# A change to a kernel

A Trainium2 kernel in Tile. Each change is traced through the code before it is run; then its result is given, and at the end why.

## The inputs

From the reference program:

~~~python
D_MODEL = 1024
BATCH = 1
SEQ = 1024
DEPTH = 1
NSA_HEADS = 8
NSA_GROUPS = 2
NSA_HPG = NSA_HEADS // NSA_GROUPS
NSA_DH = 64
CMP_STRIDE = 16
CMP_LEN = 2 * CMP_STRIDE
CMP_HIDDEN = 128
SEL_BLOCK = 64
SEL_TOPK = 16
WINDOW = 512
NSA_QBLOCK = 64
FORCE_BONUS = 1e4
RET_HEADS = 8
RET_DK = 64
RET_DV = 64
RET_CHUNK = 128
ROPE_BASE = 10000.0
D_FF = 2816
EPS = 1e-6
NEG = -1e30
NSA_QW = NSA_HEADS * NSA_DH
NSA_KVW = NSA_GROUPS * NSA_DH
RET_QW = RET_HEADS * RET_DK
RET_VW = RET_HEADS * RET_DV
IN_WIDTHS = [NSA_QW, NSA_KVW, NSA_KVW, NSA_KVW, NSA_KVW, NSA_KVW, NSA_KVW, 3 * NSA_HEADS,
             RET_QW, RET_QW, RET_VW, RET_VW, D_MODEL, D_MODEL]
IN_W = sum(IN_WIDTHS)
kernel_name = "hybrid_nsa_retention_macaron_adaln"
_drawn_inputs = setup_inputs
def setup_inputs(seed: int = 0) -> dict:
    key = jax.random.key(seed)
    ks = jax.random.split(key, 26)
    f32 = jnp.float32
    L, D = DEPTH, D_MODEL
    def nrm(k, shape, s):
        return jax.random.normal(k, shape, f32) * s
    return {
        "x": nrm(ks[0], (BATCH, SEQ, D), 1.0),
        "c": nrm(ks[1], (BATCH, D), 1.0),
        "ada_w": nrm(ks[2], (L, D, 9 * D), D ** -0.5),
        "ada_b": nrm(ks[3], (L, 9 * D), 0.01),
        "norm1_w": 1.0 + nrm(ks[4], (L, D), 0.02),
        "ffn1_w_in": nrm(ks[5], (L, D, 2 * D_FF), D ** -0.5),
        "ffn1_w_out": nrm(ks[6], (L, D_FF, D), D_FF ** -0.5),
        "norm2_w": 1.0 + nrm(ks[7], (L, D), 0.02),
        "w_in": nrm(ks[8], (L, D, IN_W), D ** -0.5),
        "cmp_k_pe": nrm(ks[9], (L, CMP_LEN, NSA_DH), 0.1),
        "cmp_k_w1": nrm(ks[10], (L, CMP_LEN * NSA_DH, CMP_HIDDEN), (CMP_LEN * NSA_DH) ** -0.5),
        "cmp_k_w2": nrm(ks[11], (L, CMP_HIDDEN, NSA_DH), CMP_HIDDEN ** -0.5),
        "cmp_v_pe": nrm(ks[12], (L, CMP_LEN, NSA_DH), 0.1),
        "cmp_v_w1": nrm(ks[13], (L, CMP_LEN * NSA_DH, CMP_HIDDEN), (CMP_LEN * NSA_DH) ** -0.5),
        "cmp_v_w2": nrm(ks[14], (L, CMP_HIDDEN, NSA_DH), CMP_HIDDEN ** -0.5),
        "ret_norm_w": 1.0 + nrm(ks[15], (L, RET_VW), 0.02),
        "w_nsa_up": nrm(ks[16], (L, NSA_QW, D), NSA_QW ** -0.5),
        "w_ret_up": nrm(ks[17], (L, RET_VW, D), RET_VW ** -0.5),
        "w_out": nrm(ks[18], (L, D, D), D ** -0.5),
        "norm3_w": 1.0 + nrm(ks[19], (L, D), 0.02),
        "ffn2_w_in": nrm(ks[20], (L, D, 2 * D_FF), D ** -0.5),
        "ffn2_w_out": nrm(ks[21], (L, D_FF, D), D_FF ** -0.5),
        "final_norm_w": 1.0 + nrm(ks[22], (D,), 0.02),
    }
def setup_inputs(seed=0):
    import zlib
    import numpy as np
    out = dict(_drawn_inputs(seed))
    spreads = {}
    factors = {'ada_b': 4.023,
     'norm1_w': 6.464,
     'norm2_w': 5.112,
     'cmp_k_pe': 75.323,
     'cmp_v_pe': 43.816,
     'ret_norm_w': 25.144,
     'norm3_w': 23.668,
     'final_norm_w': 22.243}
    for name, (base, spread) in spreads.items():
        noise = np.random.default_rng([zlib.crc32(name.encode()), seed]).standard_normal(out[name].shape)
        drawn = base * np.exp(spread * noise) if base else spread * noise
        out[name] = __import__('jax').numpy.asarray(drawn.astype(out[name].dtype))
    for name, factor in factors.items():
        out[name] = (out[name] * factor).astype(out[name].dtype)
    return out
~~~

## The kernel

This version passes the check below. Parts that the changes do not touch are left out, as marked.

~~~python
import math
from contextlib import ExitStack
import numpy as np
import concourse.bass as bass
import concourse.tile as tile
from concourse import mybir
F32 = mybir.dt.float32
F32R = mybir.dt.float32r
AF = mybir.ActivationFunctionType
ALU = mybir.AluOpType
AX = mybir.AxisListType
PSUM = bass.MemoryType.PSUM
DRAM = bass.MemoryType.DRAM
P = 128
T = 1024
D = 1024
KD = D // P
NT = T // P
H2 = 512
F = 2816
NF = F // P
# ... lines 22 to 27 stand in the diff
NL = 2
LATE = 3
FILL = ((7, 6, 5, 3, 1), (5, 3), (5, 3), (7, 6, 5, 4))
SL = 300
PL = 1
X1, X2 = 2, 4
NPT = 3
def drain(*gens):
    for g in gens:
        for _ in g:
            pass
def weave(main, fill, n):
    for _ in main:
        for _ in range(n):
            next(fill, None)
def f32(ap):
    return ap.bitcast(F32)
class Layer:
    def __init__(self, ctx, tc, ins, out):
        self.ctx, self.tc, self.nc, self.I, self.out = ctx, tc, tc.nc, ins, out
    def setup(self):
        nc, I = self.nc, self.I
        const = self.ctx.enter_context(self.tc.tile_pool(name="const", bufs=1))
# ... lines 51 to 60 stand in the diff
        nc.vector.memset(self.eps, EPS)
        self.cols = const.tile([P, 104], F32, name="cols")
# ... lines 63 to 82 stand in the diff
        w = pool.tile([P, KD, 2 * P], F32, name="ada_w", bufs=4)
        aw = self.I["ada_w"][0].rearrange("(k p) n -> p k n", p=P)
        nc.sync.dma_start(w, aw[:, :, D + 2 * e * P:D + 2 * (e + 1) * P])
        yield
        acc = pool.tile([P, 2 * P], F32, name="ada_acc0", bufs=2)
        for k in range(KD):
# ... lines 89 to 93 left out
        pm = ps.tile([P, H2], F32, name="pm")
# ... lines 95 to 100 left out
    def shift(self, pool):
        nc = self.nc
        acc = None
        for k in range(0, KD, 2):
            w = pool.tile([P, 2, D], F32, name="ada_w", bufs=4)
            nc.sync.dma_start(w, self.I["ada_w"][0].rearrange("(k p) n -> p k n", p=P)[:, k:k + 2, 0:D])
# ... lines 107 to 113 left out
    def ada(self, j, pool, ps):
        nc = self.nc
        acc = pool.tile([P, D], F32, name="ada_acc", bufs=1)
        for k in range(KD):
            w = self.W.tile([P, D], F32, name="raw", bufs=self.wr)
            nc.sync.dma_start(w, self.I["ada_w"][0, k * P:(k + 1) * P, j * D:(j + 1) * D])
# ... lines 120 to 124 left out
        pm = ps.tile([P, H2], F32, name="po")
# ... lines 126 to 138 left out
    def load_x(self, pool, ps, hf, state, xb, junk):
        nc = self.nc
        sq = pool.tile([P, 4], F32, name="x_sq", bufs=2)
        state["x", hf] = sq
        xs = []
        for t in range(4 * hf, 4 * hf + 4):
            x = xb[:, t - 4 * hf, :]
            nc.sync.dma_start(x, self.I["x"][0, t * P:(t + 1) * P, :])
            xs.append(x)
        yield
        for t, x in enumerate(xs, 4 * hf):
            nc.scalar.activation(junk, x.rearrange("p (a b) -> p a b", a=2), AF.Square, accum_out=sq[:, t - 4 * hf:t - 4 * hf + 1])
            for g in range(2):
                p = ps.tile([P, 4, P], F32, name="po")
                for i in range(4):
                    nc.tensor.transpose(p[:, i, :], x[:, (4 * g + i) * P:(4 * g + i + 1) * P], self.ident)
                eng = nc.scalar.copy if g or hf else nc.vector.tensor_copy
                eng(self.hAll[:, 4 * g:4 * g + 4, t * P:(t + 1) * P], p)
    def squares(self, d, hf, pool, state):
        nc = self.nc
        h = self.hT[d][:, hf * H2:(hf + 1) * H2]
        if d == 0:
            state[hf] = pool.tile([P, H2], F32, name="sqacc", bufs=2)
            nc.scalar.activation(state[hf], h, AF.Square)
        else:
# ... lines 164 to 175 stand in the diff
        r = pool.tile([P, 4], F32, name="rstd", bufs=2)
# ... lines 177 to 190 stand in the diff
            nc.tensor.matmul(bc[:, j * P:(j + 1) * P], self.ones, dg, start=True, stop=True)
        return bc
    def norm_u(self, i, hf, u, d, bc, shift=True, pool_lo=2):
        nc = self.nc
# ... lines 195 to 201 stand in the diff
            (nc.vector if hf or d % 2 else nc.gpsimd).tensor_sub(ul, t, f32(uh))
            return
        b = self.mod[:, 24 * i + d:24 * i + d + 1]
        nc.scalar.activation(uh, t, AF.Identity, bias=b)
        if d % pool_lo:
            nc.vector.scalar_tensor_tensor(ul, t, b, f32(uh), op0=ALU.add, op1=ALU.subtract)
        else:
            t2 = self.tmp.tile([P, H2], F32, name="tg", bufs=2)
            nc.gpsimd.tensor_scalar(t2, t, b, 1.0, op0=ALU.add, op1=ALU.mult)
            nc.gpsimd.tensor_sub(ul, t2, f32(uh))
    def split(self, raw, shape):
        nc = self.nc
        hi = self.W.tile(shape, F32R, name="wh", bufs=self.wb)
        lo = self.W.tile(shape, F32R, name="wl", bufs=self.wb)
        with self.tc.high_priority():
            nc.scalar.copy(hi, raw)
# ... lines 218 to 224 left out
    def weights(self, src, shape):
        raw = self.W.tile(shape, F32, name="raw", bufs=self.wr)
        i = self.nc.sync.dma_start(raw, src)
        if self.after is not None:
            self.tc.add_manual_dep(i.ins if hasattr(i, "ins") else i, self.after, mybir.DependencyInfo(
                mybir.DependencyClass.Sync, mybir.DependencyReason.DATA), reason="order")
        return self.split(raw, shape)
    def mm3(self, ps, pairs):
        nc = self.nc
        n = len(pairs)
        for k, ((wh, wl), (mh, ml)) in enumerate(pairs):
            for q, (a, b) in enumerate(((wh, mh), (wh, ml), (wl, mh))):
# ... lines 237 to 243 stand in the diff
        C = 2
        def load(f):
            return [self.weights(wi[:, :, o + f * P:o + (f + 1) * P], [P, KD, P]) for o in (0, F)]
        def load_out(f):
            raw = self.W.tile([P, D], F32, name="raw", bufs=self.wr)
            nc.sync.dma_start(raw, w_out[0, f * P:(f + 1) * P, :])
            wo = (pool.tile([P, D], F32R, name="woh", bufs=2), pool.tile([P, D], F32R, name="wol", bufs=2))
            nc.scalar.copy(wo[0], raw)
            nc.vector.tensor_sub(wo[1], raw, f32(wo[0]))
            return wo
        def gated(pp, hf, gh, gl, bias=None):
            s = slice(hf * H2, (hf + 1) * H2)
            sa = self.tmp.tile([P, H2], F32, name="t1", bufs=2)
            g = self.tmp.tile([P, H2], F32, name="t2", bufs=2)
# ... lines 258 to 263 left out
            nc.scalar.copy(gh[:, s], g)
            nc.vector.tensor_sub(gl[:, s], g, f32(gh[:, s]))
        def hidden():
            return (pool.tile([P, T], F32R, name="gh", bufs=2), pool.tile([P, T], F32R, name="gl", bufs=2))
        for c in range(NF // C):
            gs, wos = [], []
            fs = range(c * C, (c + 1) * C)
            if c == 0 and first is not None:
                next(first)
                ws = []
                for f in fs:
                    ws.append(load(f))
                    next(first)
                pps = [self.psA.tile([P, 2, H2], F32, name="s") for f in fs]
                pps = [[pp[:, x, :] for x in range(2)] for pp in pps]
                for d in range(KD):
                    next(first)
                    for pp, wab in zip(pps, ws):
# ... lines 282 to 285 left out
                next(first)
                p1 = [self.psO.tile([P, H2], F32, name="po") for x in range(2)]
                for p, w in zip(p1, ws[0]):
                    self.mm_u(p, w, u, 1)
                bhl = next(first)
                hp = self.tc.high_priority()
                hp.__enter__()
                pb = self.psO.tile([P, 4, P], F32, name="po")
                for x, w in enumerate(ws[0] + ws[1]):
                    for q in range(2):
# ... lines 296 to 306 stand in the diff
                next(first)
                pool = pool()
                for x, (f, pp) in enumerate(zip(fs, pps)):
                    gs.append(hidden())
                    gated(pp, 0, *gs[-1], bias[:, 2 * x:2 * x + 2])
                p2 = self.psA.tile([P, 2, H2], F32, name="s")
                for x in range(2):
                    self.mm_u(p2[:, x, :], ws[1][x], u, 1)
# ... lines 315 to 317 left out
                drain(first)
            else:
                for f in fs:
                    wab = load(f)
                    wos.append(load_out(f))
                    gs.append(hidden())
                    for hf in range(2):
                        pp = self.psA.tile([P, 2, H2], F32, name="s")
                        for x in range(2):
                            self.mm_u(pp[:, x, :], wab[x], u, hf)
                        gated([pp[:, 0, :], pp[:, 1, :]], hf, *gs[-1])
            if side:
                side.pop(0)()
            for hf in range(2):
                s = slice(hf * H2, (hf + 1) * H2)
                for d in range(KD):
                    po = self.psO.tile([P, H2], F32, name="po")
                    e = slice(d * P, (d + 1) * P)
                    self.mm3(po, [((wh[:, e], wl[:, e]), (gh[:, s], gl[:, s])) for (wh, wl), (gh, gl) in zip(wos, gs)])
# ... lines 337 to 342 stand in the diff
    def projT(self, c0, u, evac):
        w = self.weights(self.w_in[:, :, c0:c0 + P], [P, KD, P])
        for hf in range(2):
            po = self.psP.tile([P, H2], F32, name="po")
            with self.tc.high_priority(-self.lag):
                self.mm_u(po, w, u, hf)
            evac(hf, po)
            yield
    def projN(self, parts, u, evac, kg):
        nc = self.nc
        n = sum(b - a for a, b in parts)
        ws = []
        for k0 in range(0, KD, kg):
            kn = min(kg, KD - k0)
            raw = self.W.tile([P, kn, n], F32, name="raw", bufs=self.wr)
            o = 0
            for a, b in parts:
                nc.sync.dma_start(raw[:, :, o:o + b - a], self.w_in[:, k0:k0 + kn, a:b])
                o += b - a
            hi, lo = self.split(raw, [P, kn, n])
            ws += [(hi[:, k, :], lo[:, k, :]) for k in range(kn)]
        for t in range(NT):
            hf, o = divmod(t, 4)
            e = slice(o * P, (o + 1) * P)
            po = self.psO.tile([P, H2], F32, name="po")
            self.mm3(po[:, :n], [((u[hf][0][:, k, e], u[hf][1][:, k, e]), ws[k]) for k in range(KD)])
            evac(t, po[:, :n])
            yield
    def compress(self, u, keep, pool):
# ... lines 372 to 376 left out
        for b, (c0, n) in enumerate(((512, "k"), (640, "v"))):
            kst = pool.tile([P, 2, T], F32, name="kst", bufs=2)
            def evac(hf, po):
                t0 = hf * H2
                for g in range(2):
                    r = slice(64 * g, 64 * g + 64)
                    nc.scalar.copy(kst[0:64, g, t0:t0 + H2], po[r, :])
                    s = 1 - hf
                    nc.vector.tensor_copy(kst[64:128, g, t0 - 1 + s:t0 - 1 + H2], po[r, s:])
            yield from self.projT(c0, u, evac)
            w1 = pool.tile([P, 16, P], F32, name="w1", bufs=2)
# ... lines 388 to 394 stand in the diff
            peT = pool.tile([P, 16], F32, name="peT", bufs=2)
            nc.vector.tensor_copy(peT, pp[:, 0:16])
            pb = self.psO.tile([P, H2], F32, name="po")
            for o in range(16):
                nc.tensor.matmul(pb[:, 0:1], w1[:, o, :], peT[:, o:o + 1], start=o == 0, stop=o == 15)
            yield
            bias = pool.tile([P, 1], F32, name="peb", bufs=2)
            nc.vector.tensor_copy(bias, pb[:, 0:1])
            ph = self.psO.tile([P, H2], F32, name="po")
# ... lines 404 to 410 left out
            yield
            pc = self.psO.tile([P, H2], F32, name="po")
            if b == 0:
                nc.tensor.matmul(pc[0:64, 0:P], w2, hid.rearrange("p g n -> p (g n)"), start=True, stop=True)
                for g in range(2):
                    s = pc[0:64, 64 * g:64 * g + 64]
                    nc.scalar.copy(self.kch[0:64, g, :], s)
                    nc.scalar.copy(self.kch[64:128, g, :], s)
                    nc.vector.tensor_sub(self.kcl[64 * g:64 * g + 64, :], s, f32(self.kch[0:64, g, :]))
            else:
# ... lines 421 to 423 left out
                for g in range(2):
                    s = pc[0:64, 64 * g:64 * g + 64]
                    for r in range(2):
                        q = slice(64 * r, 64 * r + 64)
                        nc.scalar.copy(self.v2c[q, r, g, 0:64], s)
                        nc.vector.tensor_sub(self.v2c[q, r, g, 64:128], s, f32(self.v2c[0:64, 0, g, 0:64]))
    def ret_consts(self, pool):
        nc, I = self.nc, self.I
        self.rc = {}
        for n, shape in (("cos", [P, NT, 64]), ("sin", [P, NT, 64]), ("dec", [P, 4, 2, P]), ("qdec", [P, 4, P]),
                         ("kdec", [P, 8]), ("cdec", [P, 4])):
            t = pool.tile(shape, F32, name="rc_" + n)
            nc.sync.dma_start(t, I["k_" + n])
            self.rc[n] = t
        t = pool.tile([P, H2], F32, name="rc_w")
        nc.sync.dma_start(t, I["ret_norm_w"][0].partition_broadcast(P))
        self.rc["w"] = t
    def ret_proj(self, r, u, pool):
# ... lines 442 to 444 left out
        def rot(dst, name):
            def evac(t, po):
                p4 = po.rearrange("p (h x) -> p h x", h=4)
                t1 = self.tmp.tile([P, 4, 64], F32, name="t1", bufs=2)
                t2 = self.tmp.tile([P, 4, 64], F32, name="t2", bufs=2)
                nc.vector.tensor_mul(t1, p4, rc["cos"][:, t, None, :].to_broadcast([P, 4, 64]))
# ... lines 451 to 453 left out
                nc.gpsimd.tensor_add(dst[t], t1, t2)
# ... lines 455 to 458 left out
        def ev_v(t, po):
            v[t] = pool.tile([P, 4, 64], F32, name="rv", bufs=9)
            nc.scalar.copy(v[t].rearrange("p h x -> p (h x)"), po)
# ... lines 462 to 465 left out
        def steps():
            yield from self.projN([(1304 + c, 1304 + c + 256)], u, rot(q, "rq"), 4)
            yield from self.projN([(1816 + c, 1816 + c + 256)], u, rot(k, "rk"), 4)
            yield from self.projN([(2328 + c, 2328 + c + 256)], u, ev_v, 4)
            yield from self.projN([(2840 + c, 2840 + c + 256)], u, ev_g, 4)
        return (q, k, kd, v, gt), steps()
    def ret_core(self, r, data, pool):
        nc, rc = self.nc, self.rc
        q, k, kd, v, gt = data
        state = pool.tile([P, 2, 64], F32, name="state", bufs=2)
        var = pool.tile([P, NT, 4], F32, name="var", bufs=2)
        xs = []
        for c in range(NT):
            pt = self.psO.tile([P, 4, P], F32, name="po")
            for j in range(2):
                nc.tensor.transpose(pt[:, j, :], q[c][:, 2 * j:2 * j + 2, :].rearrange("p h x -> p (h x)"), self.ident)
                nc.tensor.transpose(pt[:, 2 + j, :], k[c][:, 2 * j:2 * j + 2, :].rearrange("p h x -> p (h x)"), self.ident)
            qT = pool.tile([P, 2, P], F32, name="qT", bufs=2)
            kT = pool.tile([P, 2, P], F32, name="kT", bufs=2)
            nc.vector.tensor_mul(qT, pt[:, 0:2, :], rc["qdec"][:, 2 * r:2 * r + 2, :])
            nc.scalar.copy(kT, pt[:, 2:4, :])
            pi = self.psA.tile([P, 2, H2], F32, name="s")
# ... lines 488 to 493 left out
            po = self.psA.tile([P, 2, H2], F32, name="s")
            for h in range(4):
# ... lines 496 to 499 left out
                if c:
                    nc.tensor.matmul(o, qT[e, j, :], state[e, j, :], start=False, stop=True)
            if c < NT - 1:
                pu = self.psO.tile([P, 2, 64], F32, name="po")
# ... lines 504 to 506 left out
                new = pool.tile([P, 2, 64], F32, name="state", bufs=2)
                if c == 0:
                    nc.vector.tensor_copy(new, pu)
                else:
                    for j in range(2):
                        nc.vector.scalar_tensor_tensor(new[:, j, :], state[:, j, :], rc["cdec"][:, 2 * r + j:2 * r + j + 1],
                                                       pu[:, j, :], op0=ALU.mult, op1=ALU.add)
                state = new
# ... lines 515 to 521 left out
            sq = self.tmp.tile([P, 4, 64], F32, name="t1", bufs=2)
            nc.gpsimd.tensor_mul(sq, x, x)
            nc.vector.tensor_reduce(var[:, c, :], sq, axis=AX.X, op=ALU.add)
            xs.append(x)
            yield
        nc.scalar.activation(var, var, AF.Sqrt, bias=self.eps, scale=1.0 / 64)
        nc.vector.reciprocal(var, var)
        for c0 in range(0, NT, 4):
            pts = [self.psO.tile([P, 4, P], F32, name="po") for _ in range(2)]
            for i in range(4):
                c = c0 + i
# ... lines 533 to 536 left out
                for j in range(2):
                    nc.tensor.transpose(pts[j][:, i, :], xf[:, j * P:(j + 1) * P], self.ident)
            for j in range(2):
                o = self.tmp.tile([P, H2], F32, name="t2", bufs=2)
                nc.scalar.copy(o, pts[j].rearrange("p a b -> p (a b)"))
                nc.sync.dma_start(self.d_ret[2 * r + j, :, c0 * P:(c0 + 4) * P], o)
            yield
    def gates_ab(self, u, d0, d1):
        nc = self.nc
        for d in range(d0, d1):
            def evac(hf, po):
                with self.tc.high_priority():
                    o = self.tmp.tile([P, H2], F32, name="tg", bufs=2)
                    nc.scalar.copy(o, po)
                    nc.sync.dma_start(self.d_gab[d, :, hf * H2:(hf + 1) * H2], o)
            yield from self.projT(3352 + d * P, u, evac)
    def nsa_proj(self, u, pool):
        nc = self.nc
        self.Kh, self.Kl = [], []
        for b, c0 in enumerate((768, 1024)):
            kh = pool.tile([P, 2, T], F32R, name="Kh%d" % b)
            kl = pool.tile([P, T], F32R, name="Kl%d" % b)
            self.Kh.append(kh)
            self.Kl.append(kl)
            def evac(hf, po):
                s = slice(hf * H2, (hf + 1) * H2)
                for g in range(2):
                    r = slice(64 * g, 64 * g + 64)
                    nc.scalar.copy(kh[0:64, g, s], po[r, :])
                    nc.scalar.copy(kh[64:128, g, s], po[r, :])
                    nc.vector.tensor_sub(kl[r, s], po[r, :], f32(kh[r, g, s]))
            yield from self.projT(c0, u, evac)
        self.V2 = pool.tile([P, NT, 2, 2, P], F32R, name="V2")
        self.gates = pool.tile([P, NT, 24], F32, name="gates")
        def ev_v(t, po):
            pv = po[:, 0:256].rearrange("p (b g d) -> p b g d", b=2, g=2)
            nc.scalar.copy(self.V2[:, t, :, :, 0:64], pv)
            nc.vector.tensor_sub(self.V2[:, t, :, :, 64:128], pv, f32(self.V2[:, t, :, :, 0:64]))
            nc.vector.tensor_copy(self.gates[:, t, :], po[:, 256:280])
        yield from self.projN([(896, 1024), (1152, 1304)], u, ev_v, 3)
# ... lines 577 to 579 left out
    def q_proj(self, p, u, pool):
        nc = self.nc
        g = p // 2
        Q = pool.tile([P, 2, T], F32R, name="Q", bufs=2)
        self.Q[p] = Q
        def evac(hf, po):
            s = slice(hf * H2, (hf + 1) * H2)
            for j in range(2):
# ... lines 588 to 590 left out
                nc.scalar.copy(Q[hr, j, s], po[r, :])
                nc.vector.tensor_sub(Q[lr, j, s], po[r, :], f32(Q[hr, j, s]))
        yield from self.projT(p * P, u, evac)
    def scores(self, ps, h, b, i, k0, kn, off):
# ... lines 595 to 599 left out
        while a < off + kn:
            z = min(off + kn, (a // H2 + 1) * H2)
            ks = slice(k0 + a - off, k0 + z - off)
            kh, kl = (self.kch[:, g, ks], self.kcl[hr, ks]) if b == 2 else (self.Kh[b][:, g, ks], self.Kl[b][hr, ks])
            nc.tensor.matmul(ps[:, a:z], self.Q[h // 2][:, h % 2, e], kh, start=True, stop=False)
            self.last = nc.tensor.matmul(ps[:, a:z], self.Q[h // 2][hr, h % 2, e], kl, start=False, stop=True)
            a = z
# ... lines 607 to 613 stand in the diff
            g = p // 2
            for i in range(NT - 1, -1, -1):
                if p and p < 3 and i == 7:
                    qg = self.q_proj(p + 1, u, qp)
                    self.after = self.last.ins.name
                    next(qg)
                    self.after = None
                elif p and p < 3 and i == 6:
                    next(qg)
                elif i in FILL[p]:
                    next(fill, None)
                if p == 3 and i == LATE:
                    drain(fill)
                    oret, onsa = late()
                    loads = [(self.d_ret[k], oret, k) for k in range(4)] + [(self.d_on[k], onsa, k) for k in range(3)]
                if p == 3 and i <= LATE:
                    for ld in loads[:NL]:
                        self.load_split(*ld, pool.tile([P, T], F32, name="ps", bufs=4))
# ... lines 632 to 638 left out
                for j in range(2):
                    h = 2 * p + j
                    P2 = (pool.tile([P, W], F32, name="ps", bufs=4), pool.tile([P, ww], F32, name="pw", bufs=4))
                    Ps.append(P2[0])
                    Pw.append(P2[1])
                    for b, (a, k0, kn) in enumerate(zip(P2, (0, w0), (W, ww))):
                        n1 = kn if kn <= H2 else (kn // 2 + P - 1) // P * P
                        for x, (c0, c1) in enumerate(((0, n1), (n1, kn))):
                            cmp = b == 1 and c1 == kn
                            if c0 == c1 and not cmp:
                                continue
# ... lines 650 to 656 stand in the diff
                            if cmp and c1 - c0 <= H2 - 64:
                                z = c1 - c0
                                self.scores(s, h, 2, i, 0, 64, z)
                                nc.vector.tensor_tensor_reduce(out=pc[:, j, :], in0=s[:, z:z + 64],
                                                               in1=mk["mc"][:, 64 * i:64 * i + 64], scale=-0.125,
                                                               scalar=3.0e38, op0=ALU.add, op1=ALU.min,
# ... lines 663 to 678 left out
                for b in blocks:
                    n = P if b[0] == 2 else 2 * P
                    if n > room:
                        groups.append([])
                        room = H2
                    groups[-1].append((b, H2 - room, n))
                    room -= n
                ot = psO.tile([P, 2 * P], F32, name="ot")
                for gi, grp in enumerate(groups):
                    pt = psT.tile([P, H2], F32, name="pt")
                    n = grp[-1][1] + grp[-1][2]
                    for (b, kt), o, _ in grp:
                        if b == 2:
                            nc.tensor.transpose(pt[:, o:o + P], pc.rearrange("p j n -> p (j n)"), self.ident)
                        else:
                            for j in range(2):
                                a = (Ps[j][:, kt * P:(kt + 1) * P] if b == 0 else
                                     Pw[j][:, kt * P - w0:(kt + 1) * P - w0])
                                nc.tensor.transpose(pt[:, o + j * P:o + (j + 1) * P], a, self.ident)
                    hi = pool.tile([P, n], F32R, name="ph", bufs=3)
                    lo = pool.tile([P, n], F32R, name="pl", bufs=3)
                    nc.scalar.copy(hi, pt[:, :n])
                    nc.vector.tensor_sub(lo, pt[:, :n], f32(hi))
                    for bi, ((b, kt), o, _) in enumerate(grp):
                        first = gi == 0 and bi == 0
                        last = gi == len(groups) - 1 and bi == len(grp) - 1
                        for m, x in enumerate((hi, lo)):
# ... lines 706 to 709 left out
                            else:
                                nc.tensor.matmul(ot, self.V2[:, kt, b, g, :], x[:, o:o + 2 * P],
                                                 start=first and m == 0, stop=last and m == 1)
                if i % 4 == 3:
                    o32 = self.tmp.tile([P, H2], F32, name="t1", bufs=2)
                th = self.tmp.tile([64, 2 * P], F32, name="t2", bufs=2)
                nc.scalar.copy(th, ot[64:128, :])
# ... lines 717 to 719 left out
                if i % 4 == 0:
                    e = slice(i * P, (i + 4) * P)
                    if p == 3 and i < 4:
                        nc.scalar.copy(onsa[0][:, p, e], o32)
# ... lines 724 to 727 left out
    def load_split(self, src, o, k, a):
        nc = self.nc
        nc.sync.dma_start(a, src)
        nc.scalar.copy(o[0][:, k, :], a)
        nc.gpsimd.tensor_sub(o[1][:, k, :], a, f32(o[0][:, k, :]))
    def merge(self, onsa, oret, mix, pool):
        nc = self.nc
        wn = self.I["w_nsa_up"][0].rearrange("(k p) n -> p k n", p=P)
        wr = self.I["w_ret_up"][0].rearrange("(k p) n -> p k n", p=P)
        for d in range(KD):
            e = slice(d * P, (d + 1) * P)
            ws = [self.weights(w[:, :, e], [P, 4, P]) for w in (wr, wn)]
            for hf in range(2):
                s = slice(hf * H2, (hf + 1) * H2)
                ga = []
                for x, o in enumerate((oret, onsa)):
# ... lines 744 to 746 left out
                    ga.append(a)
                    po = self.psO.tile([P, H2], F32, name="po")
                    self.mm3(po, [((ws[x][0][:, k, :], ws[x][1][:, k, :]), (o[0][:, k, s], o[1][:, k, s]))
                                  for k in range(4)])
                    nc.vector.tensor_mul(a, a, po)
                m = self.tmp.tile([P, H2], F32, name="t1", bufs=2)
                nc.gpsimd.tensor_add(m, ga[0], ga[1])
# ... lines 754 to 774 stand in the diff
                for g in range(2):
                    p = ps.tile([P, 4, P], F32, name="po")
                    for i in range(4):
                        nc.tensor.transpose(p[:, i, :], self.hT[4 * g + i][:, t * P:(t + 1) * P], self.ident)
                    e = slice(g * H2, (g + 1) * H2)
                    nc.vector.scalar_tensor_tensor(o[:, e], p.rearrange("p a b -> p (a b)"), r[:, j:j + 1], w[:, e],
                                                   op0=ALU.mult, op1=ALU.mult)
                nc.sync.dma_start(self.out[0, t * P:(t + 1) * P, :], o)
    def run(self, stage=9):
        tc = self.tc
        self.setup()
        state = {}
        nc = self.nc
        self.w_in = self.I["w_in"][0].rearrange("(k p) n -> p k n", p=P)
        def pool(ctx, name, side="left"):
            return ctx.enter_context(tc.tile_pool(name=name, bufs=1, side=side, reuse_waits="tile"))
        def psum(ctx, name, bufs):
            return ctx.enter_context(tc.tile_pool(name=name, bufs=bufs, space=PSUM, reuse_waits="tile"))
# ... lines 793 to 795 left out
        self.d_h = dram.tile([KD, P, T], F32, name="d_h")
        self.d_gab = dram.tile([2 * KD, P, T], F32, name="d_gab")
        self.d_ret = dram.tile([4, P, T], F32, name="d_ret")
        self.d_on = dram.tile([4, P, T], F32, name="d_on")
        self.sub = nc.vector
        self.after = None
        self.lag = 0
        self.tmp = pool(ctx, "tmp")
# ... lines 804 to 811 stand in the diff
            self.psO = self.psP = psum(c_ps, "psO", 4)
        self.psA = psum(c_ps, "psA", 2)
        self.open_W(4)
        u = []
        c_h = ExitStack()
        self.hAll = pool(c_h, "hT1", "right").tile([P, KD, T], F32, name="hT")
        self.hT = [self.hAll[:, d, :] for d in range(KD)]
        c_m = ExitStack()
        self.normp = pool(c_m, "norm1", "right")
        work = []
        def open_work():
            work.append(pool(c_m, "ffn1", "right"))
            return work[0]
        def first():
            c1, c2 = ExitStack(), ExitStack()
# ... lines 827 to 833 stand in the diff
            x0 = self.load_x(sp, po, 0, state, xb[0], self.hAll[:, 0:2, H2:])
            x1 = self.load_x(sp, po, 1, state, xb[1],
                             xb[0][:, 0, :].rearrange("p (a b) -> p a b", a=2))
            next(x0)
            next(pairs[0])
# ... lines 839 to 845 stand in the diff
            yield
            next(pairs[2])
            next(pairs[3])
            next(x1)
            self.sub = nc.vector
            yield
            for d in range(KD):
                if d % 2 == 0:
                    drain(pairs[d // 2])
# ... lines 855 to 861 stand in the diff
            u.append(half(1))
            for d in range(KD):
                self.norm_u(0, 1, u, d, bcs[1], False)
            c1.close()
            self.psO = self.psP = psum(c_ps, "psO", 4)
            yield
            acc = self.shift(sp)
            bhl = self.normp.tile([P, KD, 2], F32R, name="bhl")
            with tc.high_priority():
                pm = self.psO.tile([P, H2], F32, name="po")
# ... lines 872 to 875 left out
                nc.vector.tensor_sub(bhl[:, :, 1], self.mod[:, 0:8], f32(bhl[:, :, 0]))
            yield bhl
            c2.close()
            yield
            for hf in range(2):
                for d in range(KD):
# ... lines 882 to 896 stand in the diff
        c_h.close()
        c_n = ExitStack()
        keep = pool(c_n, "nsa_keep", "right")
        self.valid = keep.tile([P, 1], F32, name="valid")
        nc.sync.dma_start(self.valid, self.I["k_valid"])
        with ExitStack() as c1:
            rp = pool(c1, "ret", "right")
            self.ret_consts(rp)
            for r in range(2):
                data, steps = self.ret_proj(r, u, rp)
                drain(steps)
                fill = self.gates_ab(u, 4 * r, 4 * r + 4)
                weave(self.ret_core(r, data, rp), fill, 1)
                drain(fill)
        kv = pool(c_n, "kv", "right")
        with ExitStack() as c1:
            fill = self.nsa_proj(u, kv)
            weave(self.compress(u, keep, pool(c1, "cmp", "right")), fill, 1)
            drain(fill)
# ... lines 916 to 920 left out
        psS, psT, psO = psum(c_a, "psS", NS), psum(c_a, "psT", NPT), psum(c_a, "psOT", 1)
        qp = pool(c_n, "q", "right")
        self.Q = {}
        for p in range(2):
            drain(self.q_proj(p, u, qp))
# ... lines 926 to 928 left out
        def late():
            t = [big.tile([P, 4, T], F32R, name="u%d%s" % (hf, x)) for hf in range(2) for x in "hl"]
            return t[2:], t[:2]
        oret, onsa = self.attention(u, pool(c_a, "att", "right"), qp, psS, psT, psO, fill, late)
        self.lag = 0
        self.sub = nc.vector
        e = slice(H2, T)
        a = self.W.tile([P, H2], F32, name="raw", bufs=self.wr)
        nc.sync.dma_start(a, self.d_on[3, :, e])
        nc.scalar.copy(onsa[0][:, 3, e], a)
# ... lines 939 to 942 left out
        c_h, c_x, c_m = ExitStack(), ExitStack(), ExitStack()
        self.hAll = pool(c_h, "hT2", "right").tile([P, KD, T], F32, name="hT")
        self.hT = [self.hAll[:, d, :] for d in range(KD)]
        mp = pool(c_x, "mix", "right")
        mix = [tuple(mp.tile([P, KD, H2], F32R, name="m%d%s" % (hf, x)) for x in "hl") for hf in range(2)]
        with ExitStack() as c1:
# ... lines 949 to 963 stand in the diff
        self.open_W(4)
        c_m = ExitStack()
        self.normp = pool(c_m, "norm3", "right")
        state = {}
        with ExitStack() as c1:
            self.ffn(2, self.I["ffn2_w_in"], self.I["ffn2_w_out"], u, pool(c1, "ffn2", "right"), state)
        self.finish(self.W, self.psO, state)
        for c in (c_m, c_h, self.c_w, c_ps):
            c.close()
_INS = ["x", "c", "ada_w", "ada_b", "norm1_w", "ffn1_w_in", "ffn1_w_out", "norm2_w", "w_in",
        "cmp_k_pe", "cmp_k_w1", "cmp_k_w2", "cmp_v_pe", "cmp_v_w1", "cmp_v_w2", "ret_norm_w",
        "w_nsa_up", "w_ret_up", "w_out", "norm3_w", "ffn2_w_in", "ffn2_w_out", "final_norm_w"]
def constants():
    f = np.float32
    p = np.arange(P)
    pos = np.arange(T, dtype=f)
    inv = f(10000.0) ** (-np.arange(32, dtype=f) / f(32))
    ang = pos[:, None] * inv[None, :]
    cos, sin = np.cos(ang).astype(f), np.sin(ang).astype(f)
    tok = lambda a: np.ascontiguousarray(a.reshape(NT, P, -1).transpose(1, 0, 2))
    lg = np.log(1.0 - 2.0 ** (-5.0 - np.arange(8, dtype=np.float64)))
    dec = np.where(p[None, :] >= p[:, None], np.exp(-lg[:, None, None] * (p[:, None] + 1.0)), 0.0) / 8
    head = lambda pr: 2 * pr + (p // 64)
    qdec = np.stack([np.exp(lg[head(j)][:, None] * (p[None, :] + 1.0)) for j in range(4)], 1)
    kdec = np.exp(lg[None, :] * (127.0 - p[:, None])) / 8
    cdec = np.stack([np.exp(lg[head(j)] * 128.0) for j in range(4)], 1)
    neg = f(-1e30)
    tri = np.where(p[None, :] <= p[:, None], f(0), neg)
    far = np.where(p[None, :] > p[:, None], f(0), neg)
    z = np.zeros((P, P), f)
    n = np.arange(64)
    t = np.arange(T)
    mc = np.where((16 * n[None, :] + 31 <= t[:, None]) & (n[None, :] < 63), f(0), neg)
    return {
        "k_ident": np.eye(P, dtype=f),
# ... lines 999 to 1005 stand in the diff
    import concourse.bacc as bacc
    from concourse.bass_utils import run_bass_kernel_spmd
    nc = bacc.Bacc("TRN2", target_bir_lowering=False, num_devices=1)
    arrays = {n: np.ascontiguousarray(inputs[n]) for n in _INS}
    arrays.update(constants())
    args = {n: nc.dram_tensor(n, a.shape, mybir.dt.from_np(a.dtype), kind="ExternalInput").ap()
            for n, a in arrays.items()}
    out = nc.dram_tensor("out_0_dram", (1, T, D), F32, kind="ExternalOutput").ap()
# ... lines 1014 to 1017 left out
~~~

## The check

Each version is built for the chip and then run in the instruction-level simulator with its race detector on. The run must end, and the outputs must be finite and agree with the reference within bounds. A version can fail by a data race, a semaphore race, a deadlock, NaN or inf, wrong values, a read of memory that it has not written, or a refusal by the build. The simulator fills memory that was never written with NaN and refuses most reads of bytes that still belong to an earlier tile. Tile gives a tile its slot at its first write; tiles of one tag take their slots in the order in which the code first writes them, while other ready work may be reordered; a deadlock over slots is found when the kernel is built.

## Change 1, to the kernel above

~~~diff
--- before.py
+++ after.py
@@ -22,6 +22,8 @@
 EPS = 1e-6
 LAG = 500
 NS = 3
+TD = 1
+PD = 1
 SUBP = 1
 PN = 0
 PB = ((0, 1), (1, 1), (0, 2), (1, 2))
@@ -51,10 +53,6 @@
         self.const = const
         self.ident = const.tile([P, P], F32, name="ident")
         nc.sync.dma_start(self.ident, I["k_ident"])
-        rows = const.tile([88, P], F32, name="rows")
-        nc.scalar.dma_start(rows[80:88, :], I["c"].rearrange("o (j p) -> (o j) p", p=P))
-        nc.scalar.dma_start(rows[0:72, :], I["ada_b"].rearrange("o (j p) -> (o j) p", p=P))
-        nc.scalar.dma_start(rows[72:80, :], I["norm1_w"].rearrange("o (j p) -> (o j) p", p=P))
         self.ones = const.tile([P, P], F32, name="ones")
         nc.vector.memset(self.ones, 1.0)
         self.eps = const.tile([P, 1], F32, name="eps")
@@ -63,20 +61,23 @@
         self.silu_c = const.tile([P, KD], F32, name="silu_c")
         self.mod = const.tile([P, 72], F32, name="mod")
         self.ab = const.tile([P, 9, KD], F32, name="ab")
-        self.rows = rows
-    def columns(self, ps):
-        nc = self.nc
+    def columns(self, pool, ps):
+        nc, I = self.nc, self.I
+        rows = pool.tile([88, P], F32, name="rows")
+        nc.scalar.dma_start(rows[80:88, :], I["c"].rearrange("o (j p) -> (o j) p", p=P))
+        nc.scalar.dma_start(rows[0:72, :], I["ada_b"].rearrange("o (j p) -> (o j) p", p=P))
+        nc.scalar.dma_start(rows[72:80, :], I["norm1_w"].rearrange("o (j p) -> (o j) p", p=P))
         pt = ps.tile([P, H2], F32, name="po")
-        nc.tensor.transpose(pt[:, :88], self.rows, self.ident[:88, :88])
+        nc.tensor.transpose(pt[:, :88], rows, self.ident[:88, :88])
         nc.vector.tensor_copy(self.cols[:, :88], pt[:, :88])
         nc.scalar.activation(self.silu_c, self.cols[:, 80:88], AF.Silu)
     def more_columns(self, ps):
         nc = self.nc
-        rows = self.tmp.tile([16, P], F32, name="rows2", bufs=1)
+        rows = self.tmp.tile([P, P], F32, name="t1", bufs=2)
         for i, n in enumerate(("norm2_w", "norm3_w")):
             nc.sync.dma_start(rows[8 * i:8 * i + 8, :], self.I[n].rearrange("o (j p) -> (o j) p", p=P))
         pt = ps.tile([P, H2], F32, name="po")
-        nc.tensor.transpose(pt[:, :16], rows, self.ident[:16, :16])
+        nc.tensor.transpose(pt[:, :16], rows[:16, :], self.ident[:16, :16])
         nc.vector.tensor_copy(self.cols[:, 80:96], pt[:, :16])
     def scale_pair(self, e, pool, ps):
         nc = self.nc
@@ -164,12 +165,11 @@
             q = self.tmp.tile([P, H2], F32, name="t1", bufs=2)
             nc.scalar.activation(q, h, AF.Square)
             (nc.vector if d == KD - 1 else nc.gpsimd).tensor_add(state[hf], state[hf], q)
-    def rstd_cols(self, hf, pool, ps, state):
+    def rstd_cols(self, hf, pool, sums, state):
         nc = self.nc
         if ("x", hf) in state:
             sums = state.pop(("x", hf))
         else:
-            sums = ps.tile([P, H2], F32, name="po")
             for i in range(4):
                 nc.tensor.matmul(sums[:, i:i + 1], state[hf][:, i * P:(i + 1) * P], self.ones[:, 0:1],
                                  start=True, stop=True)
@@ -177,14 +177,16 @@
         nc.scalar.activation(r, sums[:, 0:4], AF.Sqrt, bias=self.eps, scale=1.0 / D)
         nc.vector.reciprocal(r, r)
         return r
-    def norm(self, i, hf, u, pool, ps, state):
-        bc = self.norm_bc(hf, pool, ps, state)
+    def norm(self, i, hf, u, pool, state):
+        ps = self.psA.tile([P, 2, H2], F32, name="s")
+        bc = self.norm_bc(hf, pool, ps[:, 0, :], ps[:, 1, :], state)
+        u.append(self.half(hf))
         for d in range(KD):
+            yield
             self.norm_u(i, hf, u, d, bc)
-    def norm_bc(self, hf, pool, ps, state, tag="po"):
-        nc = self.nc
-        r = self.rstd_cols(hf, pool, ps, state)
-        bc = ps.tile([P, H2], F32, name=tag)
+    def norm_bc(self, hf, pool, sums, bc, state):
+        nc = self.nc
+        r = self.rstd_cols(hf, pool, sums, state)
         for j in range(4):
             dg = pool.tile([P, P], F32, name="diag", bufs=2)
             nc.vector.tensor_scalar(dg, self.ident, r[:, j:j + 1], None, op0=ALU.mult)
@@ -195,7 +197,7 @@
         s = slice(hf * H2, (hf + 1) * H2)
         a = self.ab[:, 3 * i + 1, d:d + 1]
         uh, ul = u[hf][0][:, d, :], u[hf][1][:, d, :]
-        t = self.tmp.tile([P, H2], F32, name="t%d" % (1 + d % 2), bufs=2)
+        t = self.tmp.tile([P, H2], F32, name="tn", bufs=2)
         nc.vector.scalar_tensor_tensor(t, self.hT[d][:, s], a, bc, op0=ALU.mult, op1=ALU.mult)
         if not shift:
             nc.scalar.copy(uh, t)
@@ -237,7 +239,7 @@
                 nc.tensor.matmul(ps, a, b, start=k == 0 and q == 0, stop=k == n - 1 and q == 2)
     def mm_u(self, ps, w, u, hf):
         self.mm3(ps, [((w[0][:, k, :], w[1][:, k, :]), (u[hf][0][:, k, :], u[hf][1][:, k, :])) for k in range(KD)])
-    def ffn(self, i, w_in, w_out, u, pool, state, side=(), first=None):
+    def ffn(self, i, w_in, w_out, u, pool, state, side=(), first=None, then=iter(())):
         nc = self.nc
         wi = w_in[0].rearrange("(k p) n -> p k n", p=P)
         side = list(side)
@@ -296,11 +298,11 @@
                         for k in range(KD):
                             nc.tensor.matmul(pb[0:2, x, :], bhl[:, k, :], w[q][:, k, :],
                                              start=q == 0 and k == 0, stop=q == 1 and k == KD - 1)
-                rows = self.normp.tile([2, 4, P], F32, name="bias_rows")
-                nc.scalar.copy(rows, pb[0:2])
+                rows = self.tmp.tile([P, 4, P], F32, name="t1", bufs=2)
+                nc.scalar.copy(rows[0:2], pb[0:2])
                 pt = self.psO.tile([P, 4, P], F32, name="po")
                 for x in range(4):
-                    nc.tensor.transpose(pt[:, x, 0:2], rows[:, x, :], self.ident[:2, :2])
+                    nc.tensor.transpose(pt[:, x, 0:2], rows[0:2, x, :], self.ident[:2, :2])
                 bias = self.normp.tile([P, 4], F32, name="bias")
                 nc.vector.tensor_reduce(bias, pt[:, :, 0:2], axis=AX.X, op=ALU.add)
                 hp.__exit__(None, None, None)
@@ -337,6 +339,8 @@
                     self.residual(i, d, hf, po)
                     if c == NF // C - 1:
                         self.squares(d, hf, self.normp, state)
+                        if hf == 1 and d >= TD:
+                            next(then, None)
     def residual(self, i, d, hf, po):
         h = self.hT[d][:, hf * H2:(hf + 1) * H2]
         self.nc.vector.scalar_tensor_tensor(h, po, self.ab[:, 3 * i + 2, d:d + 1], h, op0=ALU.mult, op1=ALU.add)
@@ -388,7 +392,7 @@
             nc.sync.dma_start(w1, self.I["cmp_%s_w1" % n][0].rearrange("(o p) n -> p o n", p=P))
             w2 = pool.tile([P, 64], F32, name="w2", bufs=2)
             nc.sync.dma_start(w2, self.I["cmp_%s_w2" % n][0])
-            pe = pool.tile([16, P], F32, name="pe", bufs=2)
+            pe = pool.tile([16, P], F32, name="pe", bufs=1)
             nc.sync.dma_start(pe, self.I["cmp_%s_pe" % n][0].rearrange("(o s) d -> o (s d)", s=2))
             pp = self.psO.tile([P, H2], F32, name="po")
             nc.tensor.transpose(pp[:, 0:16], pe, self.ident[:16, :16])
@@ -607,7 +611,7 @@
     def attention(self, u, pool, qp, psS, psT, psO, fill, late):
         nc = self.nc
         mk = {}
-        for n, w in (("ms", T), ("mw", 640), ("mc", H2)):
+        for n, w in (("mw", 6 * P), ("mc", H2)):
             mk[n] = pool.tile([P, w], F32, name=n)
             nc.sync.dma_start(mk[n], self.I["k_" + n])
         for p in range(4):
@@ -650,7 +654,8 @@
                             s = psS.tile([P, H2], F32, name="s")
                             if c0 < c1:
                                 self.scores(s, h, b, i, k0 + c0, c1 - c0, 0)
-                                m = mk["ms"][:, T - kn + c0:T - kn + c1] if b == 0 else mk["mw"][:, 640 - kn + c0:640 - kn + c1]
+                                m0 = 6 * P - (c1 - c0) if c1 == kn else P if b == 0 else 0
+                                m = mk["mw"][:, m0:m0 + c1 - c0]
                                 nc.vector.tensor_tensor_reduce(out=a[:, c0:c1], in0=s[:, :c1 - c0], in1=m, scale=-0.125,
                                                                scalar=3.0e38, op0=ALU.add, op1=ALU.min,
                                                                accum_out=mx[:, j, 1 + b + 2 * x:2 + b + 2 * x])
@@ -754,21 +759,26 @@
                 nc.scalar.copy(mix[hf][0][:, d, :], m)
                 nc.vector.tensor_sub(mix[hf][1][:, d, :], m, f32(mix[hf][0][:, d, :]))
             self.tc.keep_in_program_order(nc.sync.dma_start(self.hT[d], self.d_h[d]))
-    def project_out(self, mix, state):
+    def project_out(self, mix, state, then):
         w = self.I["w_out"][0].rearrange("(k p) n -> p k n", p=P)
-        for d in range(KD):
-            ws = self.weights(w[:, :, d * P:(d + 1) * P], [P, KD, P])
-            for hf in range(2):
-                po = self.psO.tile([P, H2], F32, name="po")
-                self.mm_u(po, ws, mix, hf)
-                self.residual(1, d, hf, po)
-                self.squares(d, hf, self.normp, state)
+        order = [(d, hf) for d in range(KD - 2) for hf in range(2)] + [(d, hf) for hf in range(2) for d in range(KD - 2, KD)]
+        ws = {}
+        for d, hf in order:
+            if hf == 0:
+                ws[d] = self.weights(w[:, :, d * P:(d + 1) * P], [P, KD, P])
+            po = self.psO.tile([P, H2], F32, name="po")
+            self.mm_u(po, ws[d], mix, hf)
+            self.residual(1, d, hf, po)
+            self.squares(d, hf, self.normp, state)
+            if d >= KD - 2 and hf == 1:
+                for _ in range(PD):
+                    next(then, None)
     def finish(self, pool, ps, state):
         nc = self.nc
         w = pool.tile([P, D], F32, name="raw", bufs=self.wr)
         nc.sync.dma_start(w, self.I["final_norm_w"].partition_broadcast(P))
         for hf in range(2):
-            r = self.rstd_cols(hf, pool, ps, state)
+            r = self.rstd_cols(hf, pool, self.psA.tile([P, 2, H2], F32, name="s")[:, 0, :], state)
             for j in range(4):
                 t = 4 * hf + j
                 o = pool.tile([P, D], F32, name="raw", bufs=self.wr)
@@ -804,8 +814,7 @@
         big = pool(ctx, "big")
         def half(hf):
             return tuple(big.tile([P, KD, H2], F32R, name="u%d%s" % (hf, x)) for x in "hl")
-        def halves():
-            return [half(hf) for hf in range(2)]
+        self.half = half
         c_ps = ExitStack()
         def open_psum():
             self.psA = psum(c_ps, "psA", 2)
@@ -827,7 +836,7 @@
             ps = psum(c1, "ps0", 1)
             po = psum(c1, "ps1", 2)
             sp = pool(c2, "start", "right")
-            self.columns(po)
+            self.columns(sp, po)
             self.sub = nc.gpsimd
             pairs = [self.scale_pair(e, sp, ps) for e in range(4)]
             xb = [big.tile([P, 4, D], F32, name="u1%s" % x) for x in "hl"]
@@ -839,7 +848,7 @@
             drain(x0)
             u.append(half(0))
             bcs = [self.normp.tile([P, H2], F32, name="bcs%d" % hf) for hf in range(2)]
-            bc = self.norm_bc(0, self.normp, ps, state, "bc")
+            bc = self.norm_bc(0, self.normp, None, ps.tile([P, H2], F32, name="bc"), state)
             nc.scalar.copy(bcs[0], bc)
             yield
             next(pairs[1])
@@ -855,7 +864,7 @@
                 if d == X1:
                     drain(x1)
                 if d == X2:
-                    bc = self.norm_bc(1, self.normp, ps, state, "bc")
+                    bc = self.norm_bc(1, self.normp, None, ps.tile([P, H2], F32, name="bc"), state)
                     nc.scalar.copy(bcs[1], bc)
                 self.norm_u(0, 0, u, d, bcs[0], False)
                 yield
@@ -882,15 +891,17 @@
                     self.norm_u(0, hf, u, d, bcs[hf], True, PL)
         side = [lambda: self.more_columns(self.psO) or self.ada(2, work[0], self.psO)]
         side += [lambda j=j: self.ada(j, work[0], self.psO) for j in (4, 3, 5, 7, 6, 8)]
-        self.ffn(0, self.I["ffn1_w_in"], self.I["ffn1_w_out"], u, open_work, state, side, first())
+        u1 = []
+        then = self.norm(1, 0, u1, self.normp, state)
+        self.ffn(0, self.I["ffn1_w_in"], self.I["ffn1_w_out"], u, open_work, state, side, first(),
+                 then if stage != 1 else iter(()))
         if stage == 1:
             self.finish(self.W, self.psO, state)
             for c in (c_m, c_h, self.c_w, c_ps):
                 c.close()
             return
-        u = halves()
-        for hf in range(2):
-            self.norm(1, hf, u, self.normp, self.psO, state)
+        drain(then, self.norm(1, 1, u1, self.normp, state))
+        u = u1
         for d in range(KD):
             nc.sync.dma_start(self.d_h[d], self.hT[d])
         c_m.close()
@@ -949,15 +960,15 @@
             self.merge(onsa, oret, mix, pool(c1, "gab", "right"))
         self.normp = pool(c_m, "norm2", "right")
         state = {}
-        self.project_out(mix, state)
+        u = []
+        then = self.norm(2, 0, u, self.normp, state) if stage != 2 else iter(())
+        self.project_out(mix, state, then)
         if stage == 2:
             self.finish(self.W, self.psO, state)
             for c in (c_m, c_x, c_h, self.c_w, c_ps):
                 c.close()
             return
-        u = halves()
-        for hf in range(2):
-            self.norm(2, hf, u, self.normp, self.psO, state)
+        drain(then, self.norm(2, 1, u, self.normp, state))
         c_m.close()
         c_x.close()
         self.c_w.close()
@@ -999,7 +1010,7 @@
         "k_cos": tok(np.concatenate([cos, cos], 1)), "k_sin": tok(np.concatenate([-sin, sin], 1)),
         "k_dec": np.ascontiguousarray(dec.reshape(2, 2, 2, P, P).transpose(3, 0, 2, 1, 4)).reshape(P, 4, 2, P).astype(f), "k_qdec": qdec.astype(f),
         "k_kdec": kdec.astype(f), "k_cdec": cdec.astype(f),
-        "k_ms": np.concatenate([z] * 7 + [tri], 1).astype(f), "k_mw": np.concatenate([far, z, z, z, tri], 1).astype(f),
+        "k_mw": np.concatenate([far, z, z, z, z, tri], 1).astype(f),
         "k_mc": tok(mc.astype(f)).reshape(P, H2), "k_valid": (p >= 31).astype(f)[:, None],
     }
 def kernel(**inputs):
~~~

### Trace

1. The diff in order:
- TD and PD are new constants, both 1.
- `rows` [88,128] moves from `const` to the `start` pool; `columns` takes `pool`.
- `rows2` becomes a `tmp` tile of tag `t1`.
- `rstd_cols` and `norm_bc` take `sums`/`bc` regions. `norm` is a generator that takes one `psA` tile of tag `s` (two banks) and calls `self.half`.
- `norm_u` uses a new tag `tn`, 2 bufs.
- `ffn` gains `then`. `bias_rows` moves to `t1`. `next(then)` runs in the last chunk.
- `pe` goes to one buf.
- `ms` is dropped; `mw` becomes 768 wide with new indexing.
- `project_out` reorders its passes and steps `then`. `finish` takes `sums` from `psA`.
- `halves` goes. `run` wires two generators.

2. `rows`. Its three DMAs write rows 80:88, 0:72 and 72:80, all 88, before `nc.tensor.transpose(pt[:, :88], rows, ...)`. `sp` is created before `self.columns(sp, po)` and closes with c2, after the shift step. No printed line reads `self.rows` any more. The bytes are written under this name before the read.

3. `rows2` as `t1`: the DMAs write 0:8 and 8:16, and the transpose reads `rows[:16, :]` with `ident[:16, :16]`. Rows 16:128 are never read. In the bias block `rows[0:2]` is written by ScalarE from `pb[0:2]` and read as `rows[0:2, x, :]`, so only written partitions feed the PE. Could the two `t1` slots block? The bias rows are released by four transposes that depend only on `pb` and a `psO` tile, and the `gated` calls that use `t1` come later. Nothing that frees the slot waits on a later `t1` tile.

4. Normalisation in the first phase. `norm_bc(0, self.normp, None, ps.tile(..."bc"), state)` passes None for `sums`. Does anything write through None? `load_x` sets `state["x", hf]`, so `rstd_cols` takes the pop branch for hf 0. For hf 1, x1 is started before the loop and drained at d=2 (`X1`), ahead of `X2` at 4. None is never indexed. The banks are as before: tags `pm` and `bc` give 2, `ps1` 2, `psA` 4, total 8. Both keys are popped, so a later `norm` sees `("x", hf)` absent and uses `state[hf]`.

5. The new `norm`. `ps[:, 0, :]` holds `sums`, `ps[:, 1, :]` holds `bc`. Four N=1 matmuls with start=True write columns 0..3 of the first bank. ScalarE reads `sums[:, 0:4]`. The broadcast matmuls write four 128-column blocks, all 512, of the other bank, and VectorE reads that. The Trainium skill's PSUM page says `first_mm` clears bits over its bank and quadrants, not data, and collisions are per bank and quadrant. Each of these matmuls is a complete group, so cleared bits cost nothing, and `sums` and `bc` do not share a bank. Reader and writer of the same bank share a tile and so are ordered by dependencies.

6. `then` in `ffn` at c=10, the last of 11 chunks. hf=0 runs d=0..7, with `squares` finishing `state[0]` at d=7. hf=1, d=0: 0 >= 1 is false. At d=1 the first next allocates `s`, computes `bc`, appends `half(0)` and yields. d=2 gives `norm_u` 0, d=4 gives 2, d=7 gives 5; d=6 and 7 are left for `drain(then, ...)`. Is any input still being changed? `norm_u` reads `hT[d][:, 0:512]`, final after the hf=0 pass, while hf=1 residuals write columns 512:1024. `state[1]` uses the other of two `sqacc` slots.

7. `half(0)` reuses tags `u0h`/`u0l` with one buf while `ffn` is still open. Are the old halves still wanted? At c=10 all `mm_u` calls of both f precede the output loop, and that loop multiplies only `gs` and `wos`. So every reader of the old tile is earlier in the code, and the slot wait ends with those matmuls. `psA` has two slots: the last `gated` frees them before the norm writes. norm(1,1) takes the other one, and its `u1h`/`u1l` have the same earlier readers.

8. Coefficients of the earlier norm: `ab[:, 4]` and `mod[:, 24+d]`. `side` has 7 entries, popped at c=0..6 (j = 2,4,3,5,7,6,8), all before c=10. `more_columns` runs at c=0. They exist in time. The bodies of `ada` are partly left out and not altered.

9. Lazy generator: arguments are bound at the call, with `self.normp` already `norm1` (later `norm2`) and `state` the dict that `ffn` fills (later the new `{}`). `self.psA` is read when run; at `project_out`, its opening is in left-out lines, but `open_psum` opens it beside `psO`, which `merge` uses. `drain` runs norm(…,0) to the end before norm(…,1), so `u1[0]` and `u1[1]` are appended in index order.

10. `tn`: written by VectorE, read by ScalarE and by the subtraction or, where `tg` is used, by GpSimd's `tensor_scalar`; two slots, no other user. `squares` keeps `t1`, so interleaving adds no circular wait. `tg` is also written only from earlier inputs.

11. `project_out`. Order: (0,0),(0,1)…(5,0),(5,1),(6,0),(7,0),(6,1),(7,1). `ws[d]` is loaded at hf=0 in every case. At the tail `ws[6]` and `ws[7]` live together: two slots each of `wh`/`wl`. `merge` keeps two weight pairs alive over both hf in the same `self.W`, as far as the printed lines show, so two fit. (6,1) comes after `squares(7,0)`, so the first next reads a complete `state[0]`; after (7,1) comes `norm_u` 0 and the drain does 1..7. `half(0)` replaces `oret`/`onsa` tiles last read in `merge`; `mix` sits in its own pool.

12. Mask. Layout: far 0:128, zero 128:640, tri 640:768.
- b=0, kn=1024: chunks (0,512) and (512,1024); the first takes 128:640, all zero, the second 256:768, ending in tri.
- b=0, kn=640: n1 = (320+127)//128*128 = 384; 128:512 zero, then 512:768.
- b=1, kn=640: first chunk 0:384 = far, zero, zero; second 512:768 = zero, tri.
- b=1, kn=512: one chunk 256:768, with no far block, right because the window starts at key 0.
- kn=128: 640:768 = tri.
The masked values equal the old ones and `k_mw` is 768 wide, as is the tile. Removing `k_ms` leaves no printed reader.

13. `pe` with one buf: the second DMA waits for b=0's transpose, long issued. `finish` reads only columns 0:4 of its `psA` tile, all written.

14. Space per partition. `tmp` grows 4096 bytes for `tn` and loses 512 for `rows2`; `const` loses 512. ffn1 also drops 2048: net +1024. Attention drops 4096 and adds 512 in masks: net −512. cmp drops another 512: net +2560. ret and ffn2: net +3072. The total cannot be formed, since several pool shapes and `open_W` are left out; this is a residual risk of refusal.

15. Weighing: no certain fault appears. The riskiest new access is the write of `u0h` inside `ffn`, closed by `self.mm_u(pp[:, x, :], wab[x], u, hf)` standing before the output loop. The early `state[0]` read is closed by the finished hf=0 pass. The only open point is SBUF room for `tn`. The forecast is a pass.

Verdict before the run: it passes the check (chance of passing: 83 in 100).

### Result

The version passed the check.

## Why change 1 passed

A near version deadlocked:

~~~text
DeadlockException: Deadlock detected!
Tile wh_15068 (needed by I-15070, InstTensorCopy from kernel.py::220) is waiting for a slot of tag 'wh' (without tag= or offset=, a tile's tag is its name) of pool 'W2' (bufs=2); all of that tag's slots are held by wh_14998, wh_15033.
If the tiles on a line above must be live at the same time, raise bufs= for their tag or give some of them another tag.
  line 1026, in kernel: with tile.TileContext(nc, schedule_with_timeline_sim=True) as tc, ExitStack() as ctx:
~~~

From that version to this one (the hunks that bear on the fault; 5 others are left out):

~~~diff
--- before.py
+++ after.py
@@ -763,5 +762,5 @@
     def project_out(self, mix, state, then):
         w = self.I["w_out"][0].rearrange("(k p) n -> p k n", p=P)
-        order = [(d, hf) for d in range(KD - 3) for hf in range(2)] + [(d, hf) for hf in range(2) for d in range(KD - 3, KD)]
+        order = [(d, hf) for d in range(KD - 2) for hf in range(2)] + [(d, hf) for hf in range(2) for d in range(KD - 2, KD)]
         ws = {}
         for d, hf in order:
@@ -772,5 +771,5 @@
             self.residual(1, d, hf, po)
             self.squares(d, hf, self.normp, state)
-            if d >= KD - 3 and hf == 1:
+            if d >= KD - 2 and hf == 1:
                 for _ in range(PD):
                     next(then, None)
~~~

The easiest place to break was the reordered tail of `project_out`. Each `ws[d]` loaded at hf=0 must stay live until its hf=1 `mm_u`, and the message gives tag `wh` of pool `W2` two slots.

The line that keeps it right is `order = [(d, hf) for d in range(KD - 2) for hf in range(2)] + [(d, hf) for hf in range(2) for d in range(KD - 2, KD)]`. It ends in (6,0), (7,0), (6,1), (7,1), so only `ws[6]` and `ws[7]` are live together.

The near version used `KD - 3`, giving (5,0), (6,0), (7,0), (5,1), and so on. The third `wh` needed a slot while two earlier ones still awaited their hf=1 readers. Likely `wh_14998`, `wh_15033` and `wh_15068` are d = 5, 6 and 7; the message does not print d.

Running (5,1) early could not help. Its `po` tile comes after the one of (7,0) in the tag's first-write order, and that one needs the missing weights.

The slot count comes from the message, the live ranges from the code, and the first-write order from the stated rule of the check. Five other hunks also differ and are not printed, but the message names only `wh`.

On a chip. No chip run of this version is shown, and a pass in the simulator leaves that open.

The trace in hindsight. The forecast was right. Step 11 decided it: it lists the order and says `ws[6]` and `ws[7]` "live together: two slots each of `wh`/`wl`". That matches the `bufs=2` printed for `wh`. The printed code shows only `bufs=self.wb`, so the step inferred the count from `merge`, which holds two pairs over both halves.

Step 11 also says "`half(0)` replaces `oret`/`onsa` tiles". `late` returns `t[2:], t[:2]`, so the `u0` tiles are `onsa` alone; `oret` holds the `u1` tiles.

Step 14 rested on left-out pool shapes and formed no total; the result settles that the kernel fits. Step 9 relied on left-out lines for where `open_psum` is called. The final step left SBUF room as "The only open point" and did not rank the `wh` limit among the risks.

To carry over. When a loop is reordered so that loaded weights wait for a later pass, count how many tiles of that tag are live at the widest point and compare with its bufs, since later output tiles of a shared tag cannot be first written ahead of earlier ones.
